# A change to a kernel

A Trainium2 kernel in raw Bass. Each change is traced through the code before it is run; then its result is given, and at the end why.

## The inputs

From the reference program:

~~~python
D_MODEL = 1024
BATCH = 1
SEQ = 2048
DEPTH = 2
DEC_BATCH = 8
DEC_SEQ = 1
PAST_LEN = 4096
PAGE_SIZE = 128
HEAD_DIM = 64
GROUP_W = D_MODEL // 4
CONV_W = GROUP_W
CONV_K = 3
RWKV_W = GROUP_W
RWKV_HEADS = RWKV_W // HEAD_DIM
LORA_W = 64
LORA_A = 64
RWKV_SHIFT_W = 3 * RWKV_W + LORA_W + LORA_A
MLA_HEADS = GROUP_W // HEAD_DIM
Q_RANK = 256
KV_RANK = 128
NOPE_DIM = 64
ROPE_DIM = 32
V_DIM = HEAD_DIM
MLA_W = MLA_HEADS * V_DIM
N_MEM = 256
MEM_HEADS = 4
MEM_W = MEM_HEADS * HEAD_DIM
D_MIX = CONV_W + RWKV_W + MLA_W + MEM_W
IN_SPLITS = (CONV_W, CONV_W, CONV_W, CONV_W, RWKV_SHIFT_W, RWKV_W, Q_RANK, KV_RANK, ROPE_DIM, MLA_W, MEM_W, MEM_W)
D_IN = 4 * CONV_W + RWKV_SHIFT_W + RWKV_W + Q_RANK + KV_RANK + ROPE_DIM + MLA_W + 2 * MEM_W
RWKV_SPLITS = (RWKV_W, RWKV_W, RWKV_W, LORA_W, LORA_A)
Q_BLOCK = 128
RMS_EPS = 1e-6
LNX_EPS = 64e-5
ROPE_BASE = 10000.0
DECAY_SCALE = 0.6065306597
MLA_SCALE = (NOPE_DIM + ROPE_DIM) ** -0.5
NEG_INF = -1e30
~~~

The reference program's inputs, by name, type and shape:

~~~text
x_prompt: float32 [1, 2048, 1024]
x_sample: float32 [8, 1, 1024]
cache_ckv: float32 [2, 320, 128, 128]
cache_krope: float32 [2, 320, 128, 32]
cache_mem_k: float32 [2, 8, 256, 4, 64]
cache_mem_v: float32 [2, 8, 256, 4, 64]
state_conv: float32 [2, 8, 2, 256]
state_rwkv_shift: float32 [2, 8, 896]
state_rwkv: float32 [2, 8, 4, 64, 64]
page_table: int32 [8, 32]
mem_prompt: float32 [1, 256, 1024]
pre_norm_g: float32 [2, 1024]
post_norm_g: float32 [2, 1024]
w_in: float32 [2, 1024, 3360]
w_out: float32 [2, 1024, 1024]
conv_w: float32 [2, 3, 256]
rwkv_mu: float32 [2, 896]
rwkv_w0: float32 [2, 256]
rwkv_w2: float32 [2, 64, 256]
rwkv_a0: float32 [2, 256]
rwkv_a2: float32 [2, 64, 256]
rwkv_k_k: float32 [2, 256]
rwkv_k_a: float32 [2, 256]
rwkv_r_k: float32 [2, 4, 64]
rwkv_lnx_g: float32 [2, 256]
rwkv_lnx_b: float32 [2, 256]
mla_q_norm_g: float32 [2, 256]
mla_w_uq: float32 [2, 256, 384]
mla_kv_norm_g: float32 [2, 128]
mla_w_uk: float32 [2, 128, 4, 64]
mla_w_uv: float32 [2, 128, 4, 64]
mem_norm_g: float32 [2, 1024]
w_mem_k: float32 [2, 1024, 256]
w_mem_v: float32 [2, 1024, 256]
~~~

## The kernel

This version passes the check below. Parts that the changes do not touch are left out, as marked.

~~~python
from contextlib import ExitStack
import concourse.bass as bass
import numpy as np
from concourse import mybir
F32 = mybir.dt.float32
BF16 = mybir.dt.bfloat16
I32 = mybir.dt.int32
ALU = mybir.AluOpType
ACT = mybir.ActivationFunctionType
AX = mybir.AxisListType.X
MULT, ADD, SUB, POW, MAX, MIN = ALU.mult, ALU.add, ALU.subtract, ALU.pow, ALU.max, ALU.min
P = 128
D = 1024
KD = D // P
L = 2
S = 2048
NS = 8
T = 256
NB = S // T
IT = NB + 1
C = 64
HD = 64
NH = 4
PAST, PAGE, NPHYS = 4096, 128, 320
NPG = PAST // PAGE
R, RD, NOPE = 128, 32, 64
NM = 256
KC = 512
DECAY = 0.6065306597
EPS, LN_EPS = 1e-6, 64e-5
MLA_SCALE = (NOPE + RD) ** -0.5
MEM_SCALE = HD ** -0.5
NEG = -1e30
STEPS = sum((b // 2 + 1) * 8 for b in range(NB))
GROUPS = [("wlal", 1792, 128), ("k", 1280, 256), ("r", 1024, 256), ("v", 1536, 256), ("ckv", 2432, 192),
# ... lines 36 to 91 left out
    def __init__(self, l, block, m=None, e=None):
        self.m, self.e = m, e
        self.l, self.block, self.prompt = l, block, block is not None
        self.px = l * IT + block + 1 if self.prompt else l * IT
        self.ot = l * IT + (block if self.prompt else NB)
# ... lines 97 to 102 left out
        self.steps = 0
        self.turns = self.prompt and block + 1 < NB
class Sig:
    def __init__(self, ctx, nc, name, n, base=0):
        self.h, self.n, self.base = ctx.enter_context(nc.semaphore(name)), n, base
    def at(self, it, k):
        return it * self.n + (k + self.base)
def build_program(nc, a):
    ctx = ExitStack()
    with ctx:
        def sb(name, shape, dt=F32):
            return ctx.enter_context(nc.sbuf_tensor(name, shape, dt))
        begun = []
        def sig(name, n, base=0):
            s = Sig(ctx, nc, name, n, base)
            if base:
                begun.append(s)
            return s
# ... lines 121 to 126 left out
        mix = sb("mix", [P, 8, T])
        pr = sb("pr", [P, 7, T + 1])
        halo = sb("halo", [P, 7])
        qd = sb("qd", [P, 2, T])
        ckr = sb("ckr", [P, T])
        krr = sb("krr", [RD, T])
# ... lines 133 to 139 stand in the diff
        wukn = sb("wukn", [P, 256])
        wukT = sb("wukT", [64, NH, R])
        wuv = sb("wuv", [P, 256])
        w2a2 = sb("w2a2", [P, 256])
        vecrow = sb("vecrow", [NVEC, P])
        vec = sb("vec", [P, NVEC])
# ... lines 146 to 155 stand in the diff
        KR = sb("KR", [P, 2, 2, 2, P])
# ... lines 157 to 159 left out
        X0 = sb("X0", [P, 2, P]); SA = sb("SA", [P, 2, P]); BD = sb("BD", [P, 2, HD]); Sd = sb("Sd", [P, 2, HD])
        qr = sb("qr", [NOPE + RD, NH, T])
# ... lines 162 to 181 stand in the diff
        An = [flat3(OO)[:, i * 256:(i + 1) * 256].rearrange("p (h t) -> p h t", h=NH) for i in (0, 1)]
        Om = [flat3(OO)[:, i * 256:(i + 1) * 256].rearrange("p (h t) -> p h t", h=NH) for i in (2, 3)]
        ge = OO[:, 4, 0:64].rearrange("p (i t) -> p i t", i=8)
        sqn = mix[:, 5:8, :]
# ... lines 186 to 198 stand in the diff
        shn = Q96f[0:NS, 0:896]
        cvn = qr[0:2 * NS, 0, :]
        memx = hT[:, :, :].rearrange("p k t -> p (k t)")[:, 0:2 * D].rearrange("p (j d) -> p j d", j=2)
# ... lines 202 to 226 left out
        def mx(B):
            return mix if B.prompt else smix
        ident, bones, ones = K("ident"), K("bones"), K("ones")
# ... lines 230 to 276 left out
        s_ql = sig("latent_queries_done", 1)
# ... lines 278 to 291 stand in the diff
        s_ntr = sig("rwkv_natural_ready", 4)
# ... lines 293 to 306 left out
        s_sur = sig("state_updated", 4)
        s_y = sig("rwkv_out_done", 4)
        s_yr = sig("rwkv_out_read", 4)
# ... lines 310 to 312 left out
        s_lvr = sig("rwkv_group_done", 1)
# ... lines 314 to 325 stand in the diff
        s_mx = sig("mem_max_ready", 2)
# ... lines 327 to 373 left out
        def prompt_loop(eng, body, l):
# ... lines 375 to 390 stand in the diff
                sp.sem_inc(s.h, 1)
# ... lines 392 to 394 left out
            for l in range(L):
                sl = bass.ds(l, 1)
                count = [0]
                def put(dst, src):
                    sp.dma_start(dst, src).then_inc(s_lw.h, 16)
# ... lines 400 to 402 left out
                def rows(name, src):
                    n = dict(VECS)[name]
                    sp.dma_start(vecrow[VOFF[name]:VOFF[name] + n, :], src.rearrange("a (n p) -> (a n) p", p=P)).then_inc(s_lvl.h, 16)
# ... lines 406 to 424 left out
                def load_x(px, tok):
                    sp.wait_ge(s_xn.h, s_xn.at(px, 0))
                    src = xres[sl, bass.ds(tok, T), :].rearrange("a (t p) d -> p (a t) d", p=P)
# ... lines 428 to 485 left out
                def prompt_block(B, m, e):
# ... lines 487 to 498 left out
                    src = xres[sl, bass.ds(B.tok, T), :].rearrange("a (t p) d -> p (a t) d", p=P)
# ... lines 500 to 531 left out
        def _(pe):
            def mm(out, lhsT, rhs, start=True, stop=True):
                return pe.matmul(out, lhsT, rhs, start=start, stop=stop, skip_group_check=True)
            def tr(out, in_, w):
                return pe.transpose(out, in_, ident[0:w, 0:w])
# ... lines 537 to 543 left out
            def turn_x(px, j, k=1, bank=6):
                if j and bank == 6:
                    pe.wait_ge(s_hT.h, s_hT.at(px, j))
                pe.wait_ge(s_xn.h, s_xn.at(px, j + k))
# ... lines 548 to 550 left out
            def halves(bank, n, parts=P):
                return PP[bank][0:parts, :].rearrange("p (a t) -> p a t", a=2)[:, :, 0:n]
            def tile(B, t, k0=0, k1=KD):
                g, i, c, f = TILES[t]
                bank = tile_bank(t)
                if k0 == 0:
# ... lines 557 to 561 left out
                        pe.wait_ge(s_pa.h, s_pa.at(B.ip, t - 3))
# ... lines 563 to 573 stand in the diff
                        pe.wait_ge(s_pa.h, s_pa.at(B.ip, t - 1))
# ... lines 575 to 589 left out
            def rest(B, n):
                for s in range(B.steps, B.steps + n):
# ... lines 592 to 608 left out
                    elif s < 32:
# ... lines 610 to 613 left out
                        if s % 2 == 0:
                            tr(PP[7][:, j * P:(j + 1) * P], ckr[:, j * P:(j + 1) * P], P)
                        else:
# ... lines 617 to 624 stand in the diff
                key_norms(B)
# ... lines 626 to 630 left out
            def lora(B):
                pe.wait_ge(s_of.h, s_of.at(B.ot if B.prompt else B.l * IT + 1, 0))
# ... lines 633 to 638 left out
            def key_norms(B):
                pe.wait_ge(s_sq.h, s_sq.at(B.it, 1))
                mm(halves(6, B.n), bones, T2[:, :, 0:B.n]).then_inc(s_sqd.h, 1)
# ... lines 642 to 666 left out
            def latents(B):
                w = min(B.n, P)
                pe.wait_ge(s_qla.h, s_qla.at(B.it, 1))
                pe.wait_ge(s_krr.h, s_krr.at(B.it, 1))
# ... lines 671 to 677 stand in the diff
                bonus(B)
# ... lines 679 to 755 left out
                for j in range(2):
                    for c in range(2):
# ... lines 758 to 789 left out
                        for p in range(2):
                            for h in range(2):
                                o = PP[4 + c][half(h), p * 64:(p + 1) * 64]
                                mm(o, nats[j][half(c), p, 0, half(h)], gram[j][half(c), 2 * p + h, 2, :], False, False)
# ... lines 794 to 858 stand in the diff
                    q = slice(64 * h, 64 * h + 64)
# ... lines 860 to 862 left out
            def memory(B):
                def turn(j):
                    pe.wait_ge(s_mn.h, s_mn.at(B.ip, j + 1))
                    b0 = 6 * j
                    for q in range(4):
                        for t in range(2):
                            last = tr(PP[b0 + q // 2][:, (q % 2) * T + t * P:(q % 2) * T + (t + 1) * P],
                                      Pm[j][:, q, t * P:(t + 1) * P], P)
                    last.then_inc(s_mt.h, 1)
                def values(j):
                    if j == 0:
                        pe.wait_ge(s_rw.h, s_rw.at(B.it, 2))
                    pe.wait_ge(s_mtr.h, s_mtr.at(B.ip, j + 1))
                    for h in range(2):
                        for p in range(2):
                            for t in range(2):
                                last = mm(PP[2][64 * h:64 * h + 64, p * T + j * P:p * T + (j + 1) * P],
                                          memV[:, t, (2 * p + h) * 64:(2 * p + h) * 64 + 64],
                                          PTm[j][:, h, 2 * p + t, :], t == 0, t == 1)
                    return last
# ... lines 883 to 885 left out
                values(1).then_inc(s_mo.h, 1)
            def group_norm(B, part):
                if part == 0:
                    if B.prompt:
                        pe.wait_ge(s_yr.h, s_yr.at(B.ip, 4))
# ... lines 891 to 897 stand in the diff
                    mm(halves(2, B.n), bones, T2[:, :, 0:B.n]).then_inc(s_lv.h, 1)
            def project_out(B):
# ... lines 900 to 902 left out
                pe.wait_ge(s_mix.h, s_mix.at(B.ot, 1))
                if B.prompt:
                    pe.wait_ge(s_uvr.h, s_uvr.at(B.ip, 1))
# ... lines 906 to 966 left out
                def scores(half):
                    pe.wait_ge(s_dtr.h, s_dtr.at(n, 10 if half else 5))
                    out = [PP[7][32 * j:32 * j + 32, half * P:(half + 1) * P] for j in range(4)]
                    for c in range(4):
                        for j in range(4):
                            mm(out[j], QLz[:, 32 * c:32 * c + 32], kTs[j][:, c * P:(c + 1) * P], c == 0, False)
                    for j in range(4):
                        last = mm(out[j], QRz[:, b, :], krT[half][:, j * P:(j + 1) * P], False, True)
                    last.then_inc(s_ds.h, 1)
                def values():
                    pe.wait_ge(s_dxe.h, s_dxe.at(n, 1))
                    pe.wait_ge(s_dml.h, s_dml.at(n, 32))
                    mm(PP[7][:, 384:396], ones, sd[:, 52:64])
                    for p in range(2):
                        for t in range(2):
                            mm(PP[7][:, 400 + 2 * p:402 + 2 * p], dmv[:, t, p * P:(p + 1) * P], sd[:, 56 + 4 * t + 2 * p:58 + 4 * t + 2 * p],
                               t == 0, t == 1)
                    for c in range(32):
                        j = c % 4
                        last = mm(PP[7][32 * j:32 * j + NH, 256:384], Pb[:, 4 * c:4 * c + 4], pieces[c // 8][:, (c % 8) * P:(c % 8 + 1) * P],
                                  c < 4, c >= 28)
                    last.then_inc(s_dv.h, 1)
# ... lines 989 to 1080 left out
        def _(v):
            def drain():
                v.drain()
            def scalars(ap, n):
                return ap.unsqueeze(2).broadcast_to([ap.shape[0], ap.shape[1], n])
# ... lines 1086 to 1096 left out
            def halves(bank, n, parts=P):
                return PP[bank][0:parts, :].rearrange("p (a t) -> p a t", a=2)[:, :, 0:n]
# ... lines 1099 to 1285 left out
            def rwkv_chunks(B):
# ... lines 1287 to 1328 left out
                for j in range(2):
                    for c in range(2):
# ... lines 1331 to 1349 left out
                        last.then_inc(s_sur.h, 1)
                        drain()
            def centre(B):
                n = B.n
                y = yy[:, :, 0:n]
# ... lines 1355 to 1360 stand in the diff
                v.wait_ge(s_lv.h, s_lv.at(B.it, 1))
                v.tensor_scalar(T1[:, :, 0:n], halves(2, n), 1.0 / HD, LN_EPS, MULT, ADD).then_inc(s_rw.h, 1)
            def rwkv_finish(B):
# ... lines 1364 to 1372 left out
                drain()
# ... lines 1374 to 1434 stand in the diff
                for h in range(2):
                    v.tensor_reduce(top[:, 2 * h:2 * h + 2], halves(6 * j + h, T), AX, MAX)
                drain()
                v.tensor_scalar(neg, top, -MEM_SCALE, None, MULT).then_inc(s_mx.h, 1)
            def memory_norm(B, j):
                _, _, total, inv = mst[j]
# ... lines 1441 to 1444 left out
            def memory_out(B):
                v.wait_ge(s_mo.h, s_mo.at(B.ip, 1))
                v.scalar_tensor_tensor(mix[:, 6:8, :], mix[:, 6:8, :], 0.5, halves(2, T), MULT, MULT).then_inc(s_mix.h, 1)
# ... lines 1448 to 1517 left out
            def sample_queries(l):
# ... lines 1519 to 1525 left out
                src = PP[4][:, 0:32].rearrange("p (h b) -> p b h", h=NH)
# ... lines 1527 to 1575 left out
            def sample_memory(l):
                v.reciprocal(msum[:, :, :, :].rearrange("p b a h -> p (b a h)"), msum[:, :, :, :].rearrange("p b a h -> p (b a h)"))
                drain()
                for h in range(2):
# ... lines 1580 to 1583 left out
                    mm_ = smix[H, 6:8, 0:NS].rearrange("p a b -> p b a")
                    last = v.scalar_tensor_tensor(mm_, mm_, 0.5, t4, MULT, MULT)
# ... lines 1586 to 1592 stand in the diff
            v.memset(QLz[:, :], 0.0)
# ... lines 1594 to 1596 left out
            for l in range(L):
# ... lines 1598 to 1605 left out
                v.wait_ge(s_mem["kv"].h, s_mem["kv"].at(l, 2))
# ... lines 1607 to 1632 left out
                    drain()
# ... lines 1634 to 1640 stand in the diff
                    centre(B)
# ... lines 1642 to 1683 left out
        def _(act):
# ... lines 1685 to 1691 left out
            for l in range(L):
                sl, sn = bass.ds(l, 1), bass.ds(l + 1, 1)
                def squares(sums, it, tiles, w, k):
                    for j in range(tiles):
                        act.activation(junk[0:w, j * D:(j + 1) * D], memx[0:w, j, :], ACT.Square, accum_out=st[0:w, j:j + 1]).then_inc(sums.h, k)
                act.wait_ge(s_mtl.h, s_mtl.at(l, 16))
                squares(s_mem["ss"], l, 2, P, 1)
                def memory_out():
                    act.wait_ge(s_mem["kvr"].h, s_mem["kvr"].at(l, 1))
# ... lines 1701 to 1707 stand in the diff
                            act.drain()
                        act.activation(out[:, 0:D], xin[:, j, :], ACT.Square, accum_out=st[:, j:j + 1]).then_inc(s_ss.h, 2 // tiles)
                    act.drain()
                def normalise(px, j, k=1):
                    if j:
                        act.wait_ge(s_xt.h, s_xt.at(px, j))
                    act.wait_ge(s_xr.h, s_xr.at(px, j + k))
                    act.mul(xn[:, :], xin[:, j, :], st[:, 4 + j:5 + j]).then_inc(s_xn.h, k)
                def take_h(px, j, cols, k=1, bank=6):
                    act.wait_ge(s_xt.h, s_xt.at(px, j + k))
# ... lines 1718 to 1723 left out
                def take_tile(B, t, o):
                    f = TILES[t][3]
                    bank = tile_bank(t)
# ... lines 1727 to 1732 left out
                def begin(B):
# ... lines 1734 to 1736 left out
                    def take(name):
                        for t, (g, i, c, f) in enumerate(TILES):
                            if GROUPS[g][0] != name:
                                continue
                            if name == "ckv":
                                o = ckr[:, 0:n] if i == 0 else krr[:, 0:n]
                            elif name in ("wlal", "k", "r", "v"):
                                o = dst[name][:, i, 1:1 + n]
                            else:
                                o = dst[name][:, i, 0:n]
                            if B.prompt:
                                take_tile(B, t, o)
                                if B.block:
                                    decode(B.unit, t)
                            else:
                                if f == 64:
                                    act.activation(krp[:, 0:n], sproj[RD:2 * RD, t, :], ACT.Copy)
                                act.activation(o, sproj[0:o.shape[0], t, :], ACT.Copy).then_inc(s_pas.h, 1)
                    def halves(bank, m, parts=P):
                        return PP[bank][0:parts, :].rearrange("p (a t) -> p a t", a=2)[:, :, 0:m]
                    def tanh():
                        act.wait_ge(s_shift.h, s_shift.at(it, 1))
                        act.activation(pr[0:64, 6, 1:1 + n], pr[0:64, 6, 1:1 + n], ACT.Tanh).then_inc(s_th.h, 1)
# ... lines 1760 to 1769 left out
                    for p in range(2):
# ... lines 1771 to 1776 stand in the diff
                    if B.prompt:
                        act.activation(eN[:, :, :], Ls[:, :, :], ACT.Exp, scale=DECAY)
# ... lines 1779 to 1805 left out
                def decode(n, t):
# ... lines 1807 to 1832 left out
                    elif t == 9:
# ... lines 1834 to 1836 left out
                        for h in range(NH):
                            act.activation(pb[:, :, :, h], sc[:, :, h:16:NH], ACT.Exp, bias=sd[:, 28 + h:29 + h], scale=MLA_SCALE,
                                           accum_out=sd[:, 52 + h:53 + h])
# ... lines 1840 to 1846 left out
                def finish(B):
                    it, w = B.ot, min(B.n, P)
                    act.wait_ge(s_wou.h, s_wou.at(it, KD))
                    for j in range(B.tiles):
                        for i in range(2):
                            last = act.activation(junk[0:w, (2 * j + i) * 512:(2 * j + i + 1) * 512], PP[4 + 2 * j + i][0:w, :], ACT.Square,
                                                  accum_out=st[0:w, 8 + 2 * j + i:9 + 2 * j + i])
# ... lines 1854 to 1860 left out
                def block(B, m, e):
# ... lines 1862 to 1882 left out
                    def rwkv_out(n):
                        act.wait_ge(s_y.h, s_y.at(ip, n + 1))
                        if n == 0:
                            act.wait_ge(s_cv.h, s_cv.at(ip, 1))
                        act.activation(yy[:, :, n * 64:(n + 1) * 64], PP[4 + n % 2][:, 0:P].rearrange("p (a t) -> p a t", a=2), ACT.Copy).then_inc(s_yr.h, 1)
                    def gate(x, g):
                        act.drain()
                        act.activation(g[:, :, :], x, ACT.Tanh, scale=0.5).then_inc(s_ge.h, 1)
# ... lines 1891 to 1901 left out
                    for h in range(2):
                        last = act.activation(keysT[0:NOPE, h:h + 3:2, bass.ds(B.tok, T)],
                                              PP[6][64 * h:64 * h + 64, :].rearrange("p (a t) -> p a t", a=2), ACT.Copy)
# ... lines 1905 to 1916 stand in the diff
                    take_tile(B, 20, aa[:, 1, :])
                    gate(aa[:, :, :], sw)
                    if B.turns:
                        sum_squares(B.px + 1)
# ... lines 1921 to 1961 stand in the diff
                            last = act.activation(Pm[j][:, q, :], PP[6 * j + q // 2][:, (q % 2) * T:(q % 2) * T + T], ACT.Exp,
                                                  bias=mst[j][1][:, q:q + 1], scale=MEM_SCALE, accum_out=mst[j][2][:, q:q + 1])
# ... lines 1964 to 1994 left out
                px = l * IT
# ... lines 1996 to 2020 left out
        def _(pool):
# ... lines 2022 to 2114 left out
~~~

## The check

Each version is built for the chip and then run in the instruction-level simulator with its race detector on. The run must end, and the outputs must be finite and agree with the reference within bounds. A version can fail by a data race, a semaphore race, a deadlock, NaN or inf, wrong values, a read of memory that it has not written, or a refusal by the build. The simulator fills memory that was never written with NaN and refuses most reads of bytes that still belong to an earlier tile.

## Change 1, to the kernel above

~~~diff
--- before.py
+++ after.py
@@ -133,7 +133,7 @@
         mq = sb("mq", [P, 2, T])
         cxs = sb("cxs", [P, 2, T])
         u = sb("u", [P, 2, T + 2])
-        kv = sb("kv", [P, 8192 + 2048])
+        kv = sb("kv", [P, 8192 + 4096])
         memKT = sb("memKT", [P, 2, NM])
         memV = sb("memV", [P, 2, 256])
         wuq = sb("wuq", [P, 2, NH, P])
@@ -146,10 +146,9 @@
         postg = sb("postg", [P, D])
         cs = sb("cs", [NOPE + RD, 2, T])
         xin = sb("xin", [P, 2, D])
-        xn = sb("xn", [P, D])
         st = sb("st", [P, 48])
         T12 = sb("T12", [P, 4, T]); T1, T2 = T12[:, 0:2, :], T12[:, 2:4, :]
-        sw = sb("sw", [P, 2, T]); aa = sb("aa", [P, 2, T])
+        swaa = sb("swaa", [P, 4, T]); sw, aa = swaa[:, 0:2, :], swaa[:, 2:4, :]
         Ls = sb("Ls", [P, 2, T]); eP = sb("eP", [P, 2, T]); Bp = sb("Bp", [P, 2, T]); Kt = sb("Kt", [P, 2, T])
         bon = sb("bon", [P, 2, T])
         T3 = sb("T3", [P, 2, T])
@@ -162,20 +161,21 @@
         Q96 = sb("Q96", [NOPE + RD, NH, T])
         ql = sb("ql", [P, NH, NS]); qr2 = sb("qr2", [RD, NH, NS])
         Sm = sb("Sm", [P, 2, KC]); PT = sb("PT", [P, 2, 4, P]); OO = sb("OO", [P, 8, P]);
-        ml = sb("ml", [P, 6, 8])
+        ml = sb("ml", [P, 96]); mm4 = sb("mm4", [P, 4, 4])
         shs = sb("shs", [P, 7, NS]); cvs = sb("cvs", [P, 2, NS, 2]); raw = sb("raw", [P, 7, NS])
         nvec = sb("nvec", [P, 4])
-        cko = sb("cko", [NS, P]); kro = sb("kro", [P, 2, RD])
+        kro = sb("kro", [P, 2, RD])
         sns = sb("sns", [P, NS, NH])
         smix = sb("smix", [P, 8, NS]); sck = sb("sck", [P, NS]); smq = sb("smq", [P, 2, NS])
         QRz = sb("QRz", [P, NS, 32]); QLz = sb("QLz", [P, 4 * 36]); dav4 = sb("dav4", [P, P])
         mval = sb("mval", [P, NS, 2, 2]); msum = sb("msum", [P, NS, 2, 2]); sOT = sb("sOT", [P, NH, NS])
         sd = sb("sd", [P, 72]); dmx = sb("dmx", [8, 16]); fin = sb("fin", [P, 48])
         pgi = sb("pgi", [P, NS], I32); pgf = sb("pgf", [P, NS]); idf = sb("idf", [P, 5, NS])
-        idc = sb("idc", [P, 5, NS], I32); zerof = sb("zerof", [P, 32]); mhalf = sb("mhalf", [P, 1])
+        idc = sb("idc", [P, 5, NS], I32); zerof = sb("zerof", [P, 1]); mhalf = sb("mhalf", [P, 1])
         PP = [ctx.enter_context(nc.psum_tensor(f"bank{i}", [P, 512], F32)) for i in range(8)]
         keysT = kv[0:NOPE + RD, 0:8192].rearrange("p (h s) -> p h s", h=NH)
-        ckvN = kv[:, 8192:10240].rearrange("p (t r) -> p t r", r=R)
+        vals = kv[:, 8192:12288].rearrange("p (t c) -> p t c", c=256)
+        xn = swaa[:, :, :].rearrange("p a t -> p (a t)")
         heads = lambda t: t[:, :, :].rearrange("p a t -> p (a t)").rearrange("p (h t) -> p h t", t=P)
         flat3 = lambda t: t[:, :, :].rearrange("p a t -> p (a t)")
         flat4 = lambda t: t[:, :, :, :].rearrange("p a b t -> p (a b t)")
@@ -186,13 +186,21 @@
         yy = cxs
         Pm = [Sm[:, :, :].rearrange("p a (b t) -> p (a b) t", b=2), OO[:, :, :].rearrange("p (q b) t -> p q (b t)", b=2)]
         PTm = [PT, XX[:, :, :, :].rearrange("p h a t -> p (h a t)").rearrange("p (q i t) -> p q i t", q=2, i=4)]
-        mst = [[st[:, 16 + 4 * i:20 + 4 * i] for i in range(4)], [ml[:, i, 0:4] for i in range(4)]]
+        mst = [[st[:, 16 + 4 * i:20 + 4 * i] for i in range(4)], [mm4[:, i, :] for i in range(4)]]
         Qs = [flat4(PT)[:, i * 256:(i + 1) * 256].rearrange("p (h t) -> p h t", h=NH) for i in range(2)]
         XI = [flat4(XX)[:, i * 512:(i + 1) * 512].rearrange("p (k h t) -> p k h t", k=2, h=NH) for i in range(2)]
         gram = [flat4(G)[:, i * 768:(i + 1) * 768].rearrange("p (h k t) -> p h k t", h=NH, k=3) for i in range(2)]
         nats = [nat, flat3(T12)[:, 0:768].rearrange("p (a k t) -> p a k t", a=2, k=3)]
         eN, eK = (OO[:, 4 * i:4 * i + 4, :].rearrange("p a t -> p (a t)").rearrange("p (i t) -> p i t", i=2) for i in range(2))
+        cko = flat3(Sd)[0:NS, :]
         OT = XX[:, :, :, :].rearrange("p h a t -> p h (a t)")
+        ckvN = qd[:, 0, :].rearrange("p (t r) -> p t r", r=R)
+        tmax, rmax, rneg = ml[:, 0:32].rearrange("p (r k) -> p r k", k=4), ml[:, 32:40], ml[:, 40:48]
+        psum, rsum, rinv = ml[:, 48:80].rearrange("p (r k) -> p r k", k=4), ml[:, 80:88], ml[:, 88:96]
+        inv64 = T3[:, :, :].rearrange("p a (b d) -> p (a b) d", d=64)
+        whole = lambda t: t[:, :, :].rearrange("p a (b q) -> p a b q", b=2)
+        PTe = [[whole(t) for t in (T1, T2, T3, eP)],
+               [pr[:, 2 * i:2 * i + 2, 1:1 + T].rearrange("p a (b q) -> p a b q", b=2) for i in range(3)] + [whole(Ls)]]
         junk = mix[:, :, :].rearrange("p k t -> p (k t)")
         Q96f = Q96[:, :, :].rearrange("p h t -> p (h t)")
         fst = Q96f[:, 0:5 * P]
@@ -278,14 +286,14 @@
         s_qla = sig("latent_queries_read", 1)
         s_qlr = sig("sample_queries_rotated", 1)
         s_kc = sig("rotary_columns_copied", 1)
-        s_kr = sig("latents_turned", 1)
-        s_krt = sig("turned_latents_read", 1)
+        s_kr = sig("latents_turned", 2)
+        s_krt = sig("turned_latents_read", 2)
         s_krr = sig("keys_rotated", 1)
         s_kvd = sig("latents_cached", 1, base=1)
         s_coe = sig("sample_latent_rows_read", 1)
         s_ge = sig("gate_tanh_ready", 4)
         s_ges = sig("sample_gate_tanh_ready", 1)
-        s_an = sig("running_max_ready", STEPS)
+        s_an = sig("row_max_ready", 8)
         s_co = sig("latents_written", 32, base=1)
         s_rt = sig("rwkv_operands_ready", 1)
         s_nt = sig("rwkv_transposed", 2)
@@ -314,12 +322,10 @@
         s_as = sig("scores_done", STEPS)
         s_ae = sig("probs_ready", STEPS)
         s_at = sig("probs_transposed", STEPS, base=1)
-        s_ar = sig("probs_transposed_read", STEPS)
-        s_av = sig("values_summed", STEPS, base=1)
-        s_ao = sig("values_read", STEPS, base=1)
-        s_on = sig("attention_normalised", 1)
-        s_ot = sig("attention_transposed", 1)
-        s_otr = sig("attention_transposed_read", 1)
+        s_ar = [sig("even_head_probs_turned_read", STEPS // 2), sig("odd_head_probs_turned_read", STEPS // 2)]
+        s_av = sig("values_summed", STEPS // 2, base=1)
+        s_on = sig("inverse_sums_ready", 1)
+        s_otr = sig("sample_attention_ready", 1)
         s_uv = sig("attention_projected", 1)
         s_uvr = sig("attention_gated", 1)
         s_ms = sig("mem_scores_done", 2)
@@ -375,16 +381,23 @@
             for m in range(NB // 2):
                 for e in range(2):
                     body(Block(l, m * 2 + e, m, e), m, e)
-        def chunk_width(B, kc, s):
-            return min(KC, (2 * B.block + s // NH + 1) * P - kc * KC)
-        def score_bank(s):
-            return (0, 1, 6, 7)[s % 4]
+        def chunk_of(c, m):
+            row, kc = c // (m + 1), c % (m + 1)
+            return row, kc, row // 4, row // 2 % 2, row % 2
+        def chunk_width(B, c, m):
+            _, kc, _, j, _ = chunk_of(c, m)
+            return min(KC, (2 * B.block + j + 1) * P - kc * KC)
+        def copies_of(c, m):
+            row, kc, _, _, _ = chunk_of(c, m)
+            return row // 2 * (m + 1) + kc
+        def score_bank(c):
+            return (0, 1, 6, 7, 5)[c % 5]
         def tile_bank(t):
             return t % 4 if t < 15 else 6 + (t - 15) % 2 if t < 25 else 3
         def steps_before(l, m, e):
             return l * STEPS + (m + e) * (m + 1) * 8
-        def steps_done(B):
-            return steps_before(B.l, B.m, B.e) + (B.m + 1) * 8
+        def pairs_done(B):
+            return (steps_before(B.l, B.m, B.e) + (B.m + 1) * 8) // 2
         @blk.sync
         def _(sp):
             for s in begun:
@@ -563,11 +576,11 @@
                     elif t == 15:
                         pe.wait_ge(s_rw.h, s_rw.at(B.it, 1))
                     elif t == 19:
-                        pe.wait_ge(s_qla.h, s_qla.at(B.it, 1))
+                        pe.wait_ge(s_krt.h, s_krt.at(B.ip, 2))
                     elif t == 20:
                         pe.wait_ge(s_krt.h, s_krt.at(B.ip, 1))
                     elif t == 25:
-                        pe.wait_ge(s_ar.h, steps_done(B))
+                        pe.wait_ge(s_ar[1].h, pairs_done(B))
                     elif t == 26:
                         pe.wait_ge(s_pa.h, s_pa.at(B.ip, t))
                     elif t > 16:
@@ -617,8 +630,14 @@
                             q = tr(PP[7][:, T + j * RD:T + (j + 1) * RD], krr[:, j * P:(j + 1) * P], RD)
                         if s == 31:
                             q.then_inc(s_kr.h, 1)
+                    elif s < 34:
+                        if s == 32:
+                            pe.wait_ge(s_qla.h, s_qla.at(B.it, 1))
+                        q = mm(PP[6][:, (s - 32) * T:(s - 31) * T], ckr[:, (s - 32) * P:(s - 31) * P], wuv[:, :])
+                        if s == 33:
+                            q.then_inc(s_kr.h, 1)
                     else:
-                        tile(B, 19 + (s - 32) // 8, s % 8, s % 8 + 1)
+                        tile(B, 19 + (s - 34) // 8, (s - 34) % 8, (s - 34) % 8 + 1)
                 B.steps += n
             def sample_begin(B):
                 lora(B)
@@ -671,7 +690,7 @@
                 for j in range(B.tiles):
                     tr(PP[5][0:w, j * P:j * P + P], ckr[:, j * P:j * P + w], P)
                     last = tr(PP[6][0:w, j * RD:(j + 1) * RD], krr[:, j * P:j * P + w], RD)
-                last.then_inc(s_kr.h, 1)
+                last.then_inc(s_kr.h, 2)
             def rwkv_chunks(B):
                 ip = B.ip
                 pe.wait_ge(s_pa.h, s_pa.at(ip, 15))
@@ -794,65 +813,67 @@
                                 last = mm(o, SA[half(c), p, half(h)], gram[j][half(c), 2 * p + h, 0, :], False, True)
                         last.then_inc(s_y.h, 1)
                         rest(B, 2)
-                rest(B, 80 - B.steps)
+                rest(B, 82 - B.steps)
             def attention(B, l, m, e):
-                n0 = steps_before(l, m, e)
-                def scores(kc, s):
-                    kc, s = kc + s // 8, s % 8
-                    h, j, w = s % NH, s // NH, chunk_width(B, kc, s)
-                    mm(PP[score_bank(s)][:, 0:w], Q96[:, h, j * P:(j + 1) * P],
-                       keysT[:, h, kc * KC:kc * KC + w]).then_inc(s_as.h, 1)
-                def turn(kc, s):
-                    kc, s = kc + s // 8, s % 8
-                    pe.wait_ge(s_ae.h, n0 + (kc * 8 + (s + 1)))
-                    if kc * 8 + s >= 2:
-                        pe.wait_ge(s_ar.h, n0 + (kc * 8 + (s - 1)))
-                    for i in range(chunk_width(B, kc, s) // P):
-                        last = tr(PP[2 + s % 2][:, i * P:(i + 1) * P], Sm[:, s % 2, i * P:(i + 1) * P], P)
+                n0, n = steps_before(l, m, e), 8 * (m + 1)
+                def scores(c):
+                    _, kc, p, j, h = chunk_of(c, m)
+                    w = chunk_width(B, c, m)
+                    mm(PP[score_bank(c)][:, 0:w], Q96[:, 2 * p + h, j * P:(j + 1) * P],
+                       keysT[:, 2 * p + h, kc * KC:kc * KC + w]).then_inc(s_as.h, 1)
+                def turn(c):
+                    pe.wait_ge(s_ae.h, n0 + c + 1)
+                    if c >= 2:
+                        pe.wait_ge(s_ar[chunk_of(c - 2, m)[4]].h, n0 // 2 + copies_of(c - 2, m) + 1)
+                    for i in range(chunk_width(B, c, m) // P):
+                        last = tr(PP[2 + c % 2][:, i * P:(i + 1) * P], Sm[:, c % 2, i * P:(i + 1) * P], P)
                     last.then_inc(s_at.h, 1)
-                def values(kc, s):
-                    pe.wait_ge(s_ar.h, n0 + (kc * 8 + (s + 1)))
-                    pe.wait_ge(s_ao.h, n0 + (kc * 8 + max(s - 1, 0) + s_ao.base))
-                    k = chunk_width(B, kc, s) // P
+                def values(c):
+                    _, kc, p, j, h = chunk_of(c, m)
+                    if h == 0:
+                        return
+                    x = copies_of(c, m)
+                    pe.wait_ge(s_ar[0].h, n0 // 2 + x + 1)
+                    pe.wait_ge(s_ar[1].h, n0 // 2 + x + 1)
+                    even, odd = PTe[(2 * p + j) % 2][kc], PT[:, x % 2, :, :]
+                    k = chunk_width(B, c, m) // P
+                    o = slice((2 * p + j) * P, (2 * p + j + 1) * P)
                     for i in range(k):
-                        last = mm(PP[4 + s % 2][:, 0:R], PT[:, s % 2, i, :], ckvN[:, kc * 4 + i, :],
-                                  i == 0, i == k - 1)
+                        first, final = kc == 0 and i == 0, kc == m and i == k - 1
+                        v = vals[:, kc * 4 + i, 2 * p * HD:(2 * p + 2) * HD]
+                        mm(PP[4][0:HD, o], v[:, 0:HD], even[:, i // 2, i % 2, :], first, final)
+                        last = mm(PP[4][HD:P, o], v[:, HD:P], odd[:, i, :], first, final)
                     last.then_inc(s_av.h, 1)
-                def step(kc, ahead):
-                    for s in range(8):
-                        if s + 1 < 8 or ahead:
-                            turn(kc, s + 1)
-                        if s + 4 < 8 or ahead:
-                            scores(kc, s + 4)
-                        values(kc, s)
                 pe.wait_ge(s_kvd.h, s_kvd.at(B.it, 1))
-                pe.wait_ge(s_qla.h, s_qla.at(B.it, 1))
-                pe.wait_ge(s_krt.h, s_krt.at(B.ip, 1))
+                pe.wait_ge(s_krt.h, s_krt.at(B.ip, 2))
                 pe.wait_ge(s_pa.h, s_pa.at(B.ip, NTILES - 2))
-                for s in range(4):
-                    scores(0, s)
-                turn(0, 0)
-                for kc in range(m + 1):
-                    step(kc, kc < m)
+                pe.wait_ge(s_yr.h, s_yr.at(B.ip, 4))
+                for c in range(5):
+                    scores(c)
+                for c in range(n):
+                    turn(c)
+                    if c + 5 < n:
+                        scores(c + 5)
+                    if c:
+                        values(c - 1)
+                values(n - 1)
             def attention_out(B):
                 if B.prompt:
                     memory_scores(B, 0)
                     memory_scores(B, 1)
                     group_norm(B, 0)
+                    tile(B, 25)
                     pe.wait_ge(s_on.h, s_on.at(B.ip, 1))
-                    for j in range(2):
-                        for h in range(NH):
-                            last = tr(PP[4 + j][:, h * P:(h + 1) * P], OO[:, j * NH + h, :], P)
-                    last.then_inc(s_ot.h, 1)
-                    tile(B, 25)
-                pe.wait_ge(s_otr.h, s_otr.at(B.ot, 1))
-                for h in range(NH):
-                    last = mm(PP[4 + h // 2][64 * (h % 2):64 * (h % 2) + 64, 0:B.n], wuv[:, 64 * h:64 * h + 64],
-                              (OT if B.prompt else sOT)[:, h, 0:B.n])
-                last.then_inc(s_uv.h, 1)
-                if B.prompt:
+                    for i in range(4):
+                        last = mm(PP[5][:, i * P:(i + 1) * P], inv64[:, 2 * i:2 * i + 2, :], ident)
+                    last.then_inc(s_uv.h, 1)
                     group_norm(B, 1)
                     tile(B, 26)
+                    return
+                pe.wait_ge(s_otr.h, s_otr.at(B.l, 1))
+                for h in range(NH):
+                    last = mm(PP[4 + h // 2][64 * (h % 2):64 * (h % 2) + 64, 0:B.n], wuv[:, 64 * h:64 * h + 64], sOT[:, h, 0:B.n])
+                last.then_inc(s_uv.h, 1)
             def memory_scores(B, j):
                 J = slice(j * P, (j + 1) * P)
                 for h in range(2):
@@ -891,7 +912,8 @@
                     else:
                         pe.wait_ge(s_sy.h, s_sy.at(B.l, 1))
                     if B.prompt:
-                        pe.wait_ge(s_ar.h, steps_done(B))
+                        pe.wait_ge(s_ar[0].h, pairs_done(B))
+                        pe.wait_ge(s_ar[1].h, pairs_done(B))
                     mm(halves(2, B.n), bones, yy[:, :, 0:B.n]).then_inc(s_lm.h, 1)
                 else:
                     pe.wait_ge(s_lc.h, s_lc.at(B.it, 1))
@@ -1355,6 +1377,8 @@
                 v.wait_ge(s_lm.h, s_lm.at(B.it, 1))
                 v.scalar_tensor_tensor(y, halves(2, n), -1.0 / HD, y, MULT, ADD)
                 drain()
+                if B.prompt:
+                    v.wait_ge(s_av.h, pairs_done(B) + s_av.base)
                 v.tensor_tensor(T2[:, :, 0:n], y, y, MULT).then_inc(s_lc.h, 1)
             def variance(B):
                 n = B.n
@@ -1374,61 +1398,53 @@
                 v.tensor_tensor(y, y, bon[:, :, 0:n], ADD)
                 drain()
                 v.scalar_tensor_tensor(mx(B)[:, 2:4, 0:n], mx(B)[:, 2:4, 0:n], 0.5, y, MULT, MULT).then_inc(s_lvr.h, 1)
-            def attention_begin(B):
-                v.memset(ml[:, 0, :], -NEG)
-                v.memset(ml[:, 1, :], 0.0)
-                drain()
             def attention(B, l, m, e):
-                n0 = steps_before(l, m, e)
-                def masked_max(kc, s):
-                    kc, u = kc + s // 8, s % 8
-                    w, bank = chunk_width(B, kc, u), PP[score_bank(u)]
-                    v.wait_ge(s_as.h, n0 + (kc * 8 + (u + 1)))
+                n0, n = steps_before(l, m, e), 8 * (m + 1)
+                def masked_max(c):
+                    row, kc, _, _, _ = chunk_of(c, m)
+                    w, bank = chunk_width(B, c, m), PP[score_bank(c)]
+                    v.wait_ge(s_as.h, n0 + c + 1)
                     if kc == m:
                         v.tensor_tensor(bank[:, w - P:w], bank[:, w - P:w], fmask[:, :], ADD)
                         drain()
-                    v.tensor_reduce(ml[:, 2, u:u + 1], bank[:, 0:w], AX, MAX)
-                    drain()
-                    v.scalar_tensor_tensor(ml[:, 3, u:u + 1], ml[:, 2, u:u + 1], -MLA_SCALE, ml[:, 0, u:u + 1], MULT, MIN).then_inc(s_an.h, 1)
-                def sums(kc, s):
-                    u = s % 8
-                    v.wait_ge(s_ae.h, n0 + (kc * 8 + (s + 1)))
-                    v.scalar_tensor_tensor(ml[:, 1, u:u + 1], ml[:, 1, u:u + 1], ml[:, 4, u:u + 1], ml[:, 5, u:u + 1], MULT, ADD)
-                    v.tensor_copy(ml[:, 0, u:u + 1], ml[:, 3, u:u + 1])
-                def accumulate(kc, s):
-                    v.wait_ge(s_av.h, n0 + (kc * 8 + (s + 1) + s_av.base))
-                    if kc == 0:
-                        v.tensor_copy(OO[:, s, :], PP[4 + s % 2][:, 0:R]).then_inc(s_ao.h, 1)
-                    else:
-                        v.scalar_tensor_tensor(OO[:, s, :], OO[:, s, :], ml[:, 4, s:s + 1], PP[4 + s % 2][:, 0:R], MULT, ADD)\
-                            .then_inc(s_ao.h, 1)
-                def step(kc, ahead):
-                    for s in range(8):
-                        if s + 3 < 8 or ahead:
-                            masked_max(kc, s + 3)
-                        if s + 2 < 8 or ahead:
-                            sums(kc, s + 2)
-                        accumulate(kc, s)
-                masked_max(0, 0)
-                masked_max(0, 1)
-                sums(0, 0)
-                masked_max(0, 2)
-                sums(0, 1)
-                drain()
-                for kc in range(m):
-                    step(kc, True)
-                step(m, False)
-                drain()
-                v.reciprocal(ml[:, 2, :], ml[:, 1, :])
-                drain()
-                v.tensor_tensor(OO[:, :, :], OO[:, :, :], scalars(ml[:, 2, :], P), MULT).then_inc(s_on.h, 1)
+                    v.tensor_reduce(tmax[:, row, kc:kc + 1], bank[:, 0:w], AX, MAX)
+                    if kc == m:
+                        drain()
+                        v.tensor_reduce(rmax[:, row:row + 1], tmax[:, row, 0:m + 1], AX, MAX)
+                        drain()
+                        v.tensor_scalar(rneg[:, row:row + 1], rmax[:, row:row + 1], -MLA_SCALE, None, MULT).then_inc(s_an.h, 1)
+                def take_odd(c):
+                    if chunk_of(c, m)[4] == 0:
+                        return
+                    x, k = copies_of(c, m), chunk_width(B, c, m) // P
+                    v.wait_ge(s_at.h, n0 + c + 1 + s_at.base)
+                    if x >= 2:
+                        v.wait_ge(s_av.h, n0 // 2 + x - 1 + s_av.base)
+                    v.tensor_copy(PT[:, x % 2, 0:k, :], PP[2 + c % 2][:, 0:k * P].rearrange("p (a t) -> p a t", a=k)).then_inc(s_ar[1].h, 1)
+                for c in range(5):
+                    masked_max(c)
+                for c in range(n):
+                    take_odd(c)
+                    if c + 5 < n:
+                        masked_max(c + 5)
+                v.wait_ge(s_ae.h, n0 + n)
+                v.tensor_reduce(rsum, psum[:, :, 0:m + 1], AX, ADD)
+                drain()
+                v.reciprocal(rinv, rsum)
+                v.wait_ge(s_av.h, n0 // 2 + 3 * (m + 1) + s_av.base)
+                drain()
+                v.tensor_copy(inv64, scalars(rinv, 64)).then_inc(s_on.h, 1)
             def gate_attention(B):
                 n = B.n
                 v.wait_ge(s_uv.h, s_uv.at(B.ot, 1))
+                if B.prompt:
+                    x = mix[:, 4:6, :]
+                    v.scalar_tensor_tensor(x, x, 0.5, halves(4, n), MULT, MULT)
+                    drain()
+                    v.tensor_tensor(x, x, halves(5, n), MULT).then_inc(s_uvr.h, 1)
+                    return
                 for p in range(2):
-                    last = v.scalar_tensor_tensor(mx(B)[:, 4 + p, 0:n], mx(B)[:, 4 + p, 0:n], 0.5, PP[4 + p][:, 0:n], MULT, MULT)
-                if B.prompt:
-                    last.then_inc(s_uvr.h, 1)
+                    v.scalar_tensor_tensor(smix[:, 4 + p, 0:n], smix[:, 4 + p, 0:n], 0.5, PP[4 + p][:, 0:n], MULT, MULT)
             def memory_max(B, j):
                 top, neg, _, _ = mst[j]
                 v.wait_ge(s_ms.h, s_ms.at(B.ip, j + 1))
@@ -1586,7 +1602,7 @@
                 drain()
                 v.tensor_copy(st[:, 47:48], st[:, 46:47]).then_inc(s_mix.h, 1)
             v.memset(st[:, 40:48], 0.0)
-            v.memset(kv[:, 4096:10240], 0.0)
+            v.memset(kv[:, 4096:12288], 0.0)
             v.memset(X0[:, :, :], 0.0)
             v.memset(SA[:, :, :], 0.0)
             v.memset(QRz[:, :, :], 0.0)
@@ -1634,7 +1650,6 @@
                 def block(B, m, e):
                     rwkv_prepare(B)
                     rwkv_chunks(B)
-                    attention_begin(B)
                     attention(B, l, m, e)
                     memory_max(B, 0)
                     memory_max(B, 1)
@@ -1701,7 +1716,7 @@
                     for j in range(2):
                         act.dma_start(a["mem_k"][sl, j * P:(j + 1) * P, :].rearrange("a m c -> (a m) c"), T1[:, j, :]).then_inc(s_mem["out"].h, 16)
                         act.dma_start(a["mem_v"][sl, j * P:(j + 1) * P, :].rearrange("a m c -> (a m) c"), memV[:, j, :]).then_inc(s_mem["out"].h, 16)
-                def sum_squares(px, tiles=2, out=xn):
+                def sum_squares(px, tiles=2, out=flat3(OO)):
                     act.wait_ge(s_x.h, s_x.at(px, 16))
                     for j in range(tiles):
                         if j:
@@ -1771,6 +1786,7 @@
                         act.activation(sw[:, p, 0:n], halves(4, n)[:, p, :], ACT.Tanh, bias=nvec[:, p:p + 1], scale=0.5)
                         last = act.activation(aa[:, p, 0:n], halves(5, n)[:, p, :], ACT.Tanh, bias=nvec[:, 2 + p:3 + p], scale=0.5)
                     last.then_inc(s_lor.h, 1)
+                    act.wait_ge(s_co.h, s_co.at(it, 0))
                     take("qd")
                     act.wait_ge(s_sg.h, s_sg.at(it, 1))
                     act.activation(eP[:, :, 0:n], Ls[:, :, 0:n], ACT.Exp, scale=-DECAY)
@@ -1905,12 +1921,14 @@
                     last.then_inc(s_qla.h, 1)
                     act.wait_ge(s_kr.h, s_kr.at(B.it, 1))
                     act.wait_ge(s_co.h, s_co.at(B.it, 0))
-                    act.activation(ckvN[:, bass.ds(B.block * 2, 2), :], PP[7][:, 0:T].rearrange("p (a t) -> p a t", a=2), ACT.Copy)
+                    act.activation(ckvN, PP[7][:, 0:T].rearrange("p (a t) -> p a t", a=2), ACT.Copy)
                     act.activation(kro[:, :, :], PP[7][:, T:T + 2 * RD].rearrange("p (a t) -> p a t", a=2), ACT.Copy).then_inc(s_krt.h, 1)
                     act.wait_ge(s_krt.h, s_krt.at(ip, 1))
-                    for out, src in ((a["ckv"], ckvN[:, bass.ds(B.block * 2, 2), :]), (a["krope"], kro[:, :, :])):
+                    for out, src in ((a["ckv"], ckvN), (a["krope"], kro[:, :, :])):
                         act.dma_start(out[sl, bass.ds(B.tok, T), :].rearrange("a (t p) c -> p (a t) c", p=P), src).then_inc(s_co.h, 16)
                     level(2)
+                    act.wait_ge(s_kr.h, s_kr.at(B.it, 2))
+                    act.activation(vals[:, bass.ds(B.block * 2, 2), :], PP[6][:, :].rearrange("p (a t) -> p a t", a=2), ACT.Copy).then_inc(s_krt.h, 1)
                     level(3)
                     take_tile(B, 19, aa[:, 0, :])
                     level(4)
@@ -1921,41 +1939,48 @@
                     rwkv_out(0)
                     take_tile(B, 21, mix[:, 2, :])
                     rwkv_out(1)
-                    if B.turns:
-                        normalise(B.px + 1, 0)
                     take_tile(B, 22, mix[:, 3, :])
                     gate(mix[:, 2:4, :], Ls)
                     rwkv_out(2)
+                    if B.turns:
+                        act.wait_ge(s_sur.h, s_sur.at(ip, 2))
+                        normalise(B.px + 1, 0)
+                    rwkv_out(3)
                     take_tile(B, 23, mix[:, 4, :])
-                    rwkv_out(3)
                     take_tile(B, 24, mix[:, 5, :])
                     gate(mix[:, 4:6, :], Kt)
                     n0 = steps_before(l, m, e)
-                    def probs(kc, s):
-                        kc, u = kc + s // 8, s % 8
-                        w = chunk_width(B, kc, u)
-                        act.wait_ge(s_an.h, n0 + (kc * 8 + (u + 1)))
-                        act.activation(Sm[:, u % 2, 0:w], PP[score_bank(u)][:, 0:w], ACT.Exp, bias=ml[:, 3, u:u + 1],
-                                       scale=MLA_SCALE, accum_out=ml[:, 5, u:u + 1])
-                        act.activation(ml[:, 4, u:u + 1], ml[:, 0, u:u + 1], ACT.Exp, bias=ml[:, 3, u:u + 1], scale=-1.0).then_inc(s_ae.h, 1)
-                    def take(kc, s):
-                        k = chunk_width(B, kc, s) // P
-                        act.wait_ge(s_at.h, n0 + (kc * 8 + (s + 1) + s_at.base))
-                        act.wait_ge(s_av.h, n0 + (kc * 8 + max(s - 1, 0) + s_av.base))
-                        act.activation(PT[:, s % 2, 0:k, :], PP[2 + s % 2][:, 0:k * P].rearrange("p (a t) -> p a t", a=k), ACT.Copy).then_inc(s_ar.h, 1)
-                    def step(kc, ahead):
-                        for s in range(8):
-                            if s + 1 < 8 or ahead:
-                                probs(kc, s + 1)
-                            take(kc, s)
-                    probs(0, 0)
-                    for kc in range(m):
-                        step(kc, True)
-                    step(m, False)
-                    act.wait_ge(s_ot.h, s_ot.at(ip, 1))
-                    for j in range(2):
-                        last = act.activation(OT[:, :, j * P:(j + 1) * P], PP[4 + j][:, :].rearrange("p (h t) -> p h t", h=NH), ACT.Copy)
-                    last.then_inc(s_otr.h, 1)
+                    def probs(c):
+                        row, kc, _, _, _ = chunk_of(c, m)
+                        w = chunk_width(B, c, m)
+                        act.wait_ge(s_an.h, s_an.at(ip, row + 1))
+                        if c >= 2:
+                            act.wait_ge(s_at.h, n0 + c - 1 + s_at.base)
+                        act.activation(Sm[:, c % 2, 0:w], PP[score_bank(c)][:, 0:w], ACT.Exp, bias=rneg[:, row:row + 1],
+                                       scale=MLA_SCALE, accum_out=psum[:, row, kc:kc + 1]).then_inc(s_ae.h, 1)
+                    def take_even(c):
+                        _, kc, p, j, h = chunk_of(c, m)
+                        if h:
+                            return
+                        x, k = copies_of(c, m), chunk_width(B, c, m) // P
+                        act.wait_ge(s_at.h, n0 + c + 1 + s_at.base)
+                        if 2 * p + j >= 2:
+                            act.wait_ge(s_av.h, n0 // 2 + x - 2 * (m + 1) + 1 + s_av.base)
+                        o, q = PTe[(2 * p + j) % 2][kc], PP[2 + c % 2][:, 0:k * P].rearrange("p (a t) -> p a t", t=P)
+                        if k == 1:
+                            last = act.activation(o[:, 0, 0, :], PP[2 + c % 2][:, 0:P], ACT.Copy)
+                        elif k == 3:
+                            act.activation(o[:, 0, :, :], q[:, 0:2, :], ACT.Copy)
+                            last = act.activation(o[:, 1, 0, :], q[:, 2, :], ACT.Copy)
+                        else:
+                            last = act.activation(o[:, 0:k // 2, :, :], q.rearrange("p (a b) t -> p a b t", b=2), ACT.Copy)
+                        last.then_inc(s_ar[0].h, 1)
+                    n = 8 * (m + 1)
+                    probs(0)
+                    for c in range(n):
+                        if c + 1 < n:
+                            probs(c + 1)
+                        take_even(c)
                     for j in range(2):
                         act.wait_ge(s_mx.h, s_mx.at(ip, j + 1))
                         for q in range(4):
~~~

### Trace

1. Hunks in order.
 - kv grows by 2048 columns. xn moves onto the new swaa. ml becomes 96 columns and mm4 is new. cko aliases Sd, and zerof shrinks to one column.
 - ckvN aliases qd. vals takes kv 8192:12288. inv64 aliases T3. PTe aliases T1, T2, T3, eP, pr and Ls.
 - s_kr and s_krt count 2. s_an counts 8 per block. s_ar splits in two. s_av counts pairs. s_ao and s_ot go.
 - chunk_of, copies_of and a five-bank score_bank arrive.
 - PE: two steps form vals in bank 6, attention is rewritten with sums in bank 4, and inverse sums go to bank 5.
 - DVE: two-pass maximum, odd copies, inv64, new gate. The centre step gains a wait.
 - ACT: s_co wait before qd, vals copy, sum_squares into OO, normalise moved, probs and even copies.

2. Space. kv +8192 B, xn −4096 B, ml +192 B, mm4 +64 B, cko −512 B, zerof −124 B: about +3.7 KB per partition. Too many allocations are left out to form the total.

3. Counts. STEPS = 8·(1+1+2+2+3+3+4+4) = 160. `steps_before` gives 0, 8, 16, 32, 48, 72, 96, 128, and the last block ends at 160. Every value is even, so `n0 // 2` is exact. Each pair semaphore gets 4(m+1) increments per block, which is 80 per layer and matches STEPS//2.

4. Score order, m=3. Row 0 is chunks 0-3 and row 1 is chunks 4-7. Five scores go to banks 0,1,6,7,5. `probs(0)` needs row 0, ready after `masked_max(3)`. `probs(4)` needs `masked_max(7)`, hence `scores(7)`, issued after `turn(2)`. That turn needs probs 2 and the copy of chunk 0, both ahead of `probs(4)` in ACT's queue. DVE reaches 7 after an empty `take_odd(2)`.

5. A middle trip. `probs(8)` needs `masked_max(11)`, behind `take_odd(6)`. That one has x=2, so it waits for `turn(6)` and for one value pair, `values(4)`, which PE issues after `turn(5)`. `turn(6)` needs ae 7 and the odd copy of chunk 4. ACT has finished probs 7 by then, so there is no cycle. The last row (28-31) has the same distances, and at c+5≥32 the guards stop scores and maxima together. With m=0 the chunks are rows; `take_odd(5)`, x=2, needs `values(1)`, issued after `turn(2)`. Free of deadlock on the printed lines.

6. Reuse. Can `scores(c+5)` overwrite a bank still being read? It follows `turn(c)`, whose ae wait proves probs(c), and that followed the DVE maximum through s_an. Sm[c%2] is guarded by `n0 + c - 1 + s_at.base`, that is, turn(c−2). Banks 2/3 are guarded by the copy of c−2 on the engine that takes it: for m=3, c=6 checks ar[1] ≥ 1. PT[x%2] waits for pair x−2. PTe set 0 is rewritten at group 2: x=8 waits for av 1, and x=11 waits for pair 3. Each closes.

7. Bank 4 flags. A start write clears bits over the bank for the quadrants written, per the Trainium skill's PSUM page. Groups 2p+j run one after another, each complete before the next starts, and the two heads use partitions 0-63 and 64-127. Cleared bits leave finished data in place. In range, correct.

8. Widths. Block 0: 128, 256; block 1: 384, 512. k=1 and k=3 have branches; k=2 gives `o[:, 0:1]` against [P,1,2,128]; k=4 gives [P,2,2,128]. PTe supplies four buffers for kc 0..3. The pr view starts at column 1 with 256 columns. Shapes agree.

9. Normalisation. Row = 4p+2j+h. `inv64[:, 2*i:2*i+2, :]` against ident puts 1/sum of head h at partitions 64h.. and queries of group i in columns iP. That matches bank 4. T3 also belongs to PTe set 0, last read in group 2; `3 * (m + 1)` pairs cover it. T2 is protected by the wait in centre, and T1 is written only after s_lv. Gate: the first operation reads bank 4, the second bank 5, one PSUM operand each, drain between, s_uvr on the second.

10. Is bank 5 free at the start? `s_yr.at(B.ip, 4)` covers the RWKV outputs in 4 and 5. Tile 24's bank 7 is covered by NTILES−2. Before group_norm both ar counters are awaited, then tile 25 takes bank 3. Memory scores follow `turn(n-1)`, so every probs read of 0, 1, 6, 7 is over.

11. vals. Steps 32/33 write bank 6 after s_qla. ACT copies after s_kr 2, and tile 19 (bank 6) waits for s_krt 2; tile 20 (bank 7) waits for s_krt 1. Attention waits for s_krt 2 as well. The sample adds 2 to s_kr in one increment, keeping the count. Head columns 2p·64.. match wuv.

12. Can those waits lock with the levels? ACT copies vals only after level(2), and PE's step 34 needs that copy. Where PE places steps 32-34 among levels lies in omitted lines 679-755, so it stays undecided. Likewise tile 21 now ends at step 58, not 56, before rwkv_out(1). In the printed tail the outstanding tiles are harmless: tile 24 needs only tile 22 taken, which ACT takes ahead of rwkv_out(2).

13. ckvN in qd. The DMA reads qd until s_co rises. The next `take("qd")` waits `s_co.at(it, 0)` = 32·it+1, all earlier writes plus base. The write itself follows s_kr at step 31; PE completes matmuls in program order, so earlier query reads are done if they sit in earlier steps. cko in Sd: the same ACT wait precedes `eP`, which DVE's use in the next block presumably follows; the DVE wait is left out.

14. xn on sw/aa. normalise writes after `s_cv` (rwkv_out(0)) and `s_sur.at(ip, 2)`, so DVE has passed chunk 1. The convolution's gate reads are in omitted lines but plausibly ahead. The fourth gate's destination is omitted.

15. sum_squares into OO. OO also holds An, Om, eN and eK. The call follows level(4) and the take of tile 20; the last reader of Om is left out. No printed line shows a conflict. Sample s_otr, now at(l,1), matches one increment per layer once the prompt increments are removed. Widths of zerof reads are omitted.

16. Weighing. Everything printed about the new attention closes: counts, banks, flags, reuse. The riskiest new access is ACT's write of OO by sum_squares, which follows level(4) and the take of tile 20; next is xn over sw/aa, closed by the s_sur wait. The added PE steps could lock with the levels, but nothing printed shows it. The forecast is a pass, with the remaining risk in aliasing races.

Verdict before the run: it passes the check (chance of passing: 66 in 100).

### Result

The version passed the check. It also gave the right result on a Trainium2 chip.

## Why change 1 passed

A near version failed with a data race:

~~~text
RaceCondition: Single-core race (core 0)
WRITE(qd) without proper synchronization with prior op READ(qd) that updates latents_written to 17, but this WRITE only waited on latents_written >= 0. The prior op is SDMA packets on HWDGE queue of Activation (qActDynamicHW) engines 0,1,2,3,4,5,6,7,8,9,10,11,12,13,14,15 (#9 on engine 0).
Prior Instruction I-29247 : ACT DMACopy wait:S[turned_latents_read]>=1 out=[dt.float32@out_ckv_set:[[128, 128], [16384, 2], [1, 128]]] in=[dt.float32@qd_set:[[512, 128], [128, 2], [1, 128]]] queue=qActDynamicHW mode=Copy oob_is_err=True cce_op=AluOpType.bypass single_packet=False ant_dge_precooked=True  update:S[latents_written]+=16
[cut]
~~~

From that version to this one:

~~~diff
--- before.py
+++ after.py
@@ -1787,4 +1787,5 @@
                         last = act.activation(aa[:, p, 0:n], halves(5, n)[:, p, :], ACT.Tanh, bias=nvec[:, 2 + p:3 + p], scale=0.5)
                     last.then_inc(s_lor.h, 1)
+                    act.wait_ge(s_co.h, s_co.at(it, 0))
                     take("qd")
                     act.wait_ge(s_sg.h, s_sg.at(it, 1))
~~~

The easiest place to break is the new alias `ckvN = qd[:, 0, :]...`. Before the change the turned latents sat in their own columns of `kv`. Now ACT's output DMA reads them out of `qd`, and the next block's `take("qd")` writes those bytes again. Queue order on ACT does not protect a DMA's source from a later activation on ACT. The DMA page of the Trainium skill makes the full completion increment the proof that a transfer is done.

The line that keeps it right is `act.wait_ge(s_co.h, s_co.at(it, 0))` ahead of `take("qd")`. With `n = 32` and base 1 it waits for 32·it + 1, so both 16-count DMAs of each earlier pass are finished; for `it` = 1 that is 33.

The near version lacks exactly this line. Its message names the pair: a WRITE(qd) against the READ(qd) of I-29247, the DMA into `out_ckv`, which brings `latents_written` to 17 = 1 + 16, while the write waited for only >= 0. The older wait before `act.activation(ckvN, ...)` comes after `take("qd")` in a block, too late to protect it. The rule comes from the message and that page.

The trace in hindsight. The forecast was right. Step 13 decided it: it found the DMA read of `qd`, named the added wait and computed 32·it + 1, which the near version's message bears out.

Step 12 is false in "tile 21 now ends at step 58, not 56": with `19 + (s - 34) // 8` tile 21 takes s = 50 to 57, before the change 48 to 55.

Steps 12 (levels), 13 (`cko` in `Sd`, earlier query reads), 14 (convolution reads) and 15 (`OO`, `zerof`) rest on left-out lines or a guess. So does step 16's "closed by the s_sur wait", since the DVE readers of `sw` and `aa` are not printed. The pass settles the space total, the possible lock with the levels and, for the simulator's race detector, those aliases. The chip run gave the right result.

To carry over. When a change moves the source of an output DMA onto a buffer that another step refills, look for a wait for that DMA's full completion count before the first refill in the next block, not merely before the next write under the new name.
